# A change to a kernel

A Trainium2 kernel in raw Bass. Each change is traced through the code before it is run; then its result is given, and at the end why.

## The inputs

From the reference program:

~~~python
D_MODEL = 1024
BATCH = 1
SEQ = 256
DEPTH = 1
DEC_BATCH = 1
DEC_SEQ = 1024
PAST_LEN = 256
GRID_W = 64
EPS = 1e-6
D_FOURIER = 256
N_FOURIER_GROUPS = 4
D_FOURIER_GROUP = D_FOURIER // N_FOURIER_GROUPS
D_CONV = 256
CONV_WIDTH = 31
D_MLSTM = 512
N_HEADS_M = 4
HEAD_DIM_M = D_MLSTM // N_HEADS_M
N_DIRS = 2
CHUNK = 128
N_GATES = 2 * N_DIRS * N_HEADS_M
D_MIX = D_FOURIER + D_CONV + D_MLSTM
D_IN_PROJ = D_FOURIER + 2 * D_CONV + 4 * D_MLSTM + N_GATES
N_EXPERTS = 16
N_EXPERT_GROUPS = 4
EXPERTS_PER_GROUP = N_EXPERTS // N_EXPERT_GROUPS
TOP_K = 2
D_EXPERT = 256
N_MOD = 6
kernel_name = 'hybrid_fnet_conformer_mlstm_moe_diffusion_step'
~~~

The reference program's inputs, by name, type and shape:

~~~text
x_prompt: float32 [1, 256, 1024]
x_sample: float32 [1, 1024, 1024]
state_C: float32 [1, 1, 2, 4, 128, 128]
state_n: float32 [1, 1, 2, 4, 128]
state_m: float32 [1, 1, 2, 4]
c: float32 [1, 1024]
c_ctx: float32 [1024]
w_ada: float32 [1, 1024, 6144]
b_ada: float32 [1, 6144]
norm1_g: float32 [1, 1024]
norm2_g: float32 [1, 1024]
w_in: float32 [1, 1024, 2832]
w_fnet: float32 [1, 256, 256]
w_dw: float32 [1, 31, 256]
b_dw: float32 [1, 256]
conv_ln_g: float32 [1, 256]
conv_ln_b: float32 [1, 256]
w_pw: float32 [1, 256, 256]
b_gate: float32 [1, 16]
g_mh: float32 [1, 512]
w_out: float32 [1, 1024, 1024]
w_router: float32 [1024, 16]
b_router: float32 [16]
w_exp_gate: float32 [1, 16, 1024, 256]
w_exp_up: float32 [1, 16, 1024, 256]
w_exp_down: float32 [1, 16, 256, 1024]
final_g: float32 [1024]
~~~

## The kernel

This version passes the check below. Parts that the changes do not touch are left out, as marked.

~~~python
import numpy as np
import concourse.bass as bass
from concourse import mybir
from contextlib import ExitStack
F32 = mybir.dt.float32
F32R = mybir.dt.float32r
I32 = mybir.dt.int32
BF16 = mybir.dt.bfloat16
U32 = mybir.dt.uint32
ALU = mybir.AluOpType
ACT = mybir.ActivationFunctionType
AX = mybir.AxisListType
P = 128
D = 1024
KD = D // P
TP, TS = 256, 1024
T = TP + TS
NT = T // P
PT_TILES = TP // P
HT = T // 2
# ... lines 21 to 24 left out
FE = 256
TAPS, PAD = 31, 15
EPS = 1e-6
GRID_W = 64
NCH = 23
XA, CA, GT, QQ, KK, OO = 0, 2, 4, 6, 10, 14
NSLOT = 18
NADA = 48
ADA_FIRST = 16
ROWG = 36
NBLK = 36
SK = 4
WARM = 3
HK = 4
MORE = 4
LATE = 2
HELD = (7, 9)
LAG = 2
FILL = (0, 36, 48, 52)
NBMIN = 2 * T // P + 1
NEG = -1.0e30
C_CTX, C_C, C_G1, C_BDW, C_LNG, C_LNB, C_GMH, C_WDW = 0, 8, 16, 24, 26, 28, 30, 34
NROWS1 = C_WDW + 2 * TAPS
def program(nc, a, o):
    ctx = ExitStack()
    def sbuf(name, shape, dt=F32):
        return ctx.enter_context(nc.sbuf_tensor(name, shape, dt))
    def sem(name):
        return ctx.enter_context(nc.semaphore(name))
    with nc.sbuf_tensor("input_parts", [P, 8 * T], F32R) as input_parts, nc.sbuf_tensor("weight_parts", [P, 4 * D], F32R) as weight_parts:
# ... lines 55 to 60 left out
    with nc.sbuf_tensor("expert_parts", [P, 8 * T + 4 * D], F32R) as expert_parts:
        gate_home = [[expert_parts[:, i * 4 * D:i * 4 * D + 2 * D] for i in range(2)], [expert_parts[:, 8 * D:10 * D]]]
        down_home = [[expert_parts[:, c * D:(c + 2) * D] for c in cs] for cs in ((2, 6), (10, 12))]
        yparts = expert_parts[:, 10 * D:14 * D].rearrange("p (v b c) -> p v b c", v=2, b=LATE)
    RA = sbuf("RA", [P, 8 * T])
    RS = sbuf("RS", [P, 4 * D])
    with nc.sbuf_tensor("slot_parts", [P, NSLOT * T], F32R) as slot_parts:
        aTl = slot_parts[:, 19 * D:19 * D + 2 * FE].rearrange("p (b j t) -> p b j t", b=2, j=2)
    RB = sbuf("RB", [P, NSLOT * T])
    with nc.sbuf_tensor("row_of_slot", [P, 5 * D], F32R) as row_of_slot:
        owner = row_of_slot[:, 0:LATE * T].rearrange("p (b t) -> p b t", b=LATE)
        gate_home[1].append(row_of_slot[:, 0:2 * D])
        xl0 = LATE * T
        xTl = row_of_slot[:, xl0:xl0 + 2 * SK * P].rearrange("p (b k t) -> p b k t", b=2, k=SK)
        aTh = row_of_slot[:, xl0 + 2 * SK * P:xl0 + 2 * SK * P + 2 * FE].rearrange("p (b j t) -> p b j t", b=2, j=2)
        heads_lo = row_of_slot[:, 0:2 * D].rearrange("p (k n) -> p k n", k=2)
        headp = row_of_slot[:, 4 * D:5 * D].rearrange("p (b v k t) -> p b v k t", b=2, v=2, k=2)
    RC = sbuf("RC", [P, NT * NH * (HD + 1)])
    with nc.sbuf_tensor("heads_weight", [P, 4 * D], F32R) as heads_weight:
        heads_hi = heads_weight[:, :].rearrange("p (s b n) -> p s b n", s=2, b=2)[:, :, 0]
        xTh = heads_weight[:, 2 * D:4 * D].rearrange("p (b k t) -> p b k t", b=2, k=KD)[:, :, 0:SK]
# ... lines 82 to 87 stand in the diff
    gsum4 = sbuf("gsum4", [P, NE])
    gsel = gsum4[:, 0:2]
    ident = sbuf("ident", [P, P])
    colv = sbuf("colv", [P, NROWS1])
    bada = sbuf("bada", [P, ADA_FIRST])
    mod = sbuf("mod", [P, 2, ADA_FIRST])
    silc = sbuf("silc", [P, KD, 2])
# ... lines 95 to 109 left out
    raw = RW[:, :].rearrange("p (r k n) -> p r k n", r=4, k=KD)
    LI = RE[0:ROWG, 0:T]
    LF = RE[0:ROWG, T:2 * T]
    fbuf = RE[:, 2 * T:3 * T].rearrange("p (b t) -> p b t", b=2)
# ... lines 114 to 121 left out
    rows_w = ident[:, :].bitcast(BF16)
    ADA_HOME = ((RA, 0), (RA, 5), (RA, 1), (RA, 6), (RA, 2), (RA, 7), (RW, 2), (RW, 3),
# ... lines 124 to 137 left out
    psum = ctx.enter_context(nc.psum_tensor("psum", [P, 8, 512], F32))
    row1 = RE[:, 0:ADA_FIRST * P]
    MROWS = [(64, 0, 0, 16), (96, 0, 16, 32)]
    ROWS64, ROWS96 = 16 * P, 16 * P
    def modrow(b):
        part, place, c0, c1 = MROWS[b]
        return RE[part:part + 2, place * P:(place + c1 - c0) * P]
# ... lines 145 to 166 left out
    bada0 = 8 * T - ROWS64
    assert fa <= bada0
    rowC = RE[0:ROWG, 2 * T:3 * T]
    rowD = RB[0:ROWG, GT * HT:(GT + 2) * HT]
    rowE = RC[0:ROWG, va:va + T]
    rowG = RC[0:ROWG, va + T:va + 2 * T]
# ... lines 173 to 180 left out
    ctso = RW[:, 2048:2048 + 6 * Q4].rearrange("p (g i k) -> p g i k", g=3, i=2)
    ones1 = sbuf("ones1", [P, 1])
    Hd = RA[:, :].rearrange("p (d t e) -> p d t e", d=2, t=NT)
    nmb = RW[:, 0:1024].rearrange("p (b h t) -> p b h t", b=2, h=NH)
    Dm = RW[:, 1024:2048].rearrange("p (b h t) -> p b h t", b=2, h=NH)
    St = RW[:, 2048:3072].rearrange("p (b h t) -> p b h t", b=2, h=NH)
    kw = RW[:, 3072:4096].rearrange("p (b h t) -> p b h t", b=2, h=NH)
    E1 = HD + 1
    Cst = RE[:, 0:4 * NH * E1].rearrange("p (c h e) -> p c h e", c=4, h=NH)
    nb = 4 * NH * E1
    t1b = RE[:, nb:nb + 2 * NH * E1].rearrange("p (b h e) -> p b h e", b=2, h=NH)
    numb = RE[:, nb + 2 * NH * E1:nb + 3 * NH * E1].rearrange("p (h e) -> p h e", h=NH)
# ... lines 193 to 197 left out
    A2 = RW[:, 0:2 * D].rearrange("p (s c) -> p s c", s=2)
    B2 = RW[:, 2 * D:4 * D].rearrange("p (s c) -> p s c", s=2)
# ... lines 200 to 206 left out
    h2 = RE[:, 0:2 * D].rearrange("p (b c) -> p b c", b=2)
    WE = KD * 2 * FE + 2 * D
# ... lines 209 to 227 left out
    idxS = maskb[:, 0:NBLK].bitcast(U32)
    idxsc = sbuf("idxsc", [P, 2, 1], U32)
    wslot, ofprompt = maskf[:, 0:NBLK], maskf[:, NBLK:2 * NBLK]
    idxU = maskb[:, NBLK:2 * NBLK + 1].bitcast(U32)
    idxc = sbuf("idxc", [P, 2, 1], U32)
    eidI = sbuf("eidI", [P, NBLK], I32)
    offI = sbuf("offI", [P, NBLK], I32)
    endI = sbuf("endI", [P, NE], I32)
    listI = sbuf("listI", [P, NE], I32)
    trip = sbuf("trip", [P, 1], I32)
# ... lines 238 to 244 stand in the diff
    act_a = RB[:, mb + 2 * FE:mb + 4 * FE].rearrange("p (b f) -> p b f", b=2)
    assert mb + 4 * FE <= 19 * D and 19 * D + 2 * FE <= rb + 2 * D
    G_U = SK * 2 * FE
    D_U = KD * 2 * FE
    SPLIT0 = 2 * NCH + HK + NT - 1 + 2 + NT - MORE
    yb = RE[:, 0:2 * D].rearrange("p (b c) -> p b c", b=2)
    gmix, gmix_last = RC[:, 4 * D:5 * D], RE[:, 2 * D:3 * D]
    token = RE[:, 2 * D:2 * D + T]
    rowid = maskf[:, 2 * NBLK:3 * NBLK]
    SUM_BANK = (4, 6, 2, 0)
    HALF = (slice(0, 512), slice(512, D))
    xacc = RB[:, 0:NT * D].rearrange("p (t c) -> p t c", t=NT)
    sqb = RB[:, 10 * D:12 * D].rearrange("p (b c) -> p b c", b=2)
    outb = RB[:, 12 * D:15 * D].rearrange("p (b c) -> p b c", b=3)
    h2_dram = nc.dram_tensor("h2_scratch", (T, D), F32, kind="Internal").ap()
    acc_dram = nc.dram_tensor("acc_scratch", (T + P, D), F32, kind="Internal").ap()
    modrow_dram = nc.dram_tensor("modrow_scratch", (2, 32 * P), F32, kind="Internal").ap()
# ... lines 262 to 284 left out
    route_ok = sem("route_ok")
    w_full = sem("w_full")
    idx_ok = sem("idx_ok")
    xg_full = [sem("xg_full0"), sem("xg_full1")]
    xt_ps = sem("xt_ps")
    xt_ok = sem("xt_ok")
    xl_ok = sem("xl_ok")
# ... lines 292 to 331 left out
    whi_ok = sem("whi_ok")
    wlo_ok = sem("wlo_ok")
# ... lines 334 to 392 left out
    gm_dram = nc.dram_tensor("gm_scratch", (2, NH, T), F32, kind="Internal").ap()
# ... lines 394 to 404 left out
    NORM_Q = {t: q for q, t in enumerate(NORM_ORDER)}
    assert [t for _, t in DONE[:PT_TILES]] == NORM_ORDER[:PT_TILES]
    def due(n, lag):
        last = n == NU - 1
        return [q for q, (m, _) in enumerate(DONE) if m + lag == n or (last and m + lag > n)]
# ... lines 410 to 437 left out
    place = [2 * D, 0, 0]
    def scratch(n, r=0):
        reg = (RE, RS, RC)[r]
        place[r] += n
        return reg[:, place[r] - n:place[r]]
    NTE = NT * NE
    score, selv, rank, hot1, hot2, taken, tmp16, cum = (scratch(NTE) for _ in range(8))
    gsum, grank, gbest = (scratch(NT * NGRP) for _ in range(3))
    counts, nblk, ends, total = (scratch(NE) for _ in range(4))
    wsum, eidf, blk0, third = scratch(NT), scratch(NBLK), scratch(NBLK), scratch(NBLK)
    BATCH = NT - 3
    free0 = 10 * HT + NX * D
    pairs_a = [RB[:, free0 + i * 4 * NE * BATCH:free0 + (i + 1) * 4 * NE * BATCH] for i in range(2)]
    pairs_b = [scratch(4 * NE * (NT - BATCH), 1) for _ in range(2)]
    N2, NB2 = 2 * NT, 2 * BATCH
    big = scratch(max(N2 * NE, NBLK * 15, 2 * NE * NE), 1)
    inblk = scratch(NT * NBLK, 1).bitcast(BF16).rearrange("p (n b) -> p n b", b=NBLK)
    offhot_late = scratch((NT - BATCH) * P, 2).bitcast(BF16).rearrange("p (n o) -> p n o", o=P)
    offhot_batch = RA[:, 8 * D:8 * D + BATCH * P].bitcast(BF16).rearrange("p (n o) -> p n o", o=P)
    blkhot = scratch(2 * NT * NBLK, 2).bitcast(BF16).rearrange("p (n v b) -> p n v b", v=2, b=NBLK)
    blkw = scratch(3 * NT * NBLK, 2).bitcast(BF16).rearrange("p (n v b) -> p n v b", v=3, b=NBLK)
    wpart = scratch(3 * NT, 2).bitcast(BF16).rearrange("p (v n) -> p v n", v=3)
    wrest, padrow = scratch(2 * NT, 2), scratch(NBLK, 2)
    assert place[0] <= 3 * T and place[1] <= 4 * D and place[2] <= 4 * D
    first_hot = 2 * D + 3 * NTE
    hot12 = RE[:, first_hot:first_hot + 2 * NTE].rearrange("p (j t e) -> p t j e", j=2, e=NE)
    gfree = gcol[:, :, :, :, :].rearrange("p q t d h -> p (q t d h)")
    place_in, base_of, full_of, offs = (gfree[:, i * N2:(i + 1) * N2] for i in range(4))
    passed = gfree[:, 4 * N2:4 * N2 + NB2 * (NT - 1)].rearrange("p (n b) -> p n b", b=NT - 1)
    picked = pairs_a[0][:, 0:2 * BATCH * NE]
    def offhot(q):
        return offhot_batch[:, q] if q < NB2 else offhot_late[:, q - NB2]
    X1_ALL = 2 * NT + 2
    SUMS = {t: X1_ALL + 1 + sum(q not in HELD for q in range(t)) for t in range(NT) if t not in HELD}
    O_ALL = NT + 1
    def summed_rows(t):
        b = SUM_BANK[t % 4]
        return psum[:, b:b + 2, :]
# ... lines 476 to 479 left out
    def _(sp):
# ... lines 481 to 488 left out
        for h in range(2):
            n0 = h * NCH
            def load_proj(n, r, c, free):
                sp.wait_ge(wlo_ok, free)
                src = a["w_in"][c] if isinstance(c, int) else a["w_in"][bass.ds(c, 1)].rearrange("a p k n -> (a p) k n")
                sp.dma_start(raw[:, r], src).then_inc(raw_full[r], 16)
            def load_ada(i, r):
                sp.wait_ge(ada_used, i + (ADA_FIRST - 1))
                src = a["w_late"][i] if isinstance(i, int) else a["w_late"][bass.ds(i, 1)].rearrange("a p n -> (a p) n")
                sp.dma_start(RW[:, r * D:(r + 1) * D], src).then_inc(raw_full[r], 16)
            if h == 0:
# ... lines 500 to 502 left out
                sp.dma_start(RW[:, 2 * D:3 * D], a["w_late"][0]).then_inc(raw_full[2], 16)
# ... lines 504 to 507 left out
            if h == 0:
                sp.dma_start(RW[:, 3 * D:4 * D], a["w_late"][1]).then_inc(raw_full[3], 16)
# ... lines 510 to 548 left out
        sp.wait_ge(wlo_ok, 2 * NCH)
# ... lines 550 to 596 left out
        def store_h2(t):
            sp.wait_ge(h2_ok, 2 * (t + 1) + (1 if t == NT - 1 else 0))
            sp.dma_start(h2_dram[t * P:(t + 1) * P], h2[:, t % 2]).then_inc(h2_out[t % 2], 16)
            sp.dma_start(acc_dram[t * P:(t + 1) * P], x1[:, t % 2]).then_inc(h2_out[t % 2], 16)
        WP = WE // WPART
        def load_part(r, src, q):
            sp.dma_start(wexp[:, r * WE + q * WP:r * WE + (q + 1) * WP], src[:, q * WP:(q + 1) * WP]).then_inc(w_full, 16)
# ... lines 604 to 632 left out
        sp.wait_ge(wlo_ok, SPLIT0)
# ... lines 634 to 641 left out
        sp.wait_ge(route_ok, 5)
        sp.wait_ge(xg_full[0], 16)
        sp.wait_ge(xg_full[1], 16)
        def listed(n):
            e = sp.value_load(listI[0:1, n], min_val=0, max_val=NE - 1)
            return a["w_exp"][bass.ds(e, 1)].rearrange("a p n -> (a p) n")
        load_expert(2, listed(slice(2, 3)), 16 * WPART * 2)
        with sp.Fori(1, NE // 3) as i:
            for r in range(3):
                done = sp.value_load(endI[0:1, bass.ds(i * 3 + (r - 3), 1)], min_val=1, max_val=NBLK)
                src = listed(bass.ds(i * 3 + r, 1))
                sp.wait_ge(w_full, i * (48 * WPART) + 16 * WPART * r)
                sp.wait_ge(gu_ps, done)
                sp.wait_ge(wlo_ok, done * 3 + SPLIT0)
                load_expert(r, src, None)
        done = sp.value_load(endI[0:1, NE - 4:NE - 3], min_val=1, max_val=NBLK)
        src = listed(slice(NE - 1, NE))
        sp.wait_ge(gu_ps, done)
        sp.wait_ge(wlo_ok, done * 3 + SPLIT0)
        load_expert(0, src, 16 * WPART * (NE - 1))
        pairs = sp.value_load(tripm[0:1, 0:1], min_val=1, max_val=NBLK // 2 - 2)
        sp.wait_ge(out_done, 16 * 6)
        sp.wait_ge(route_ok, 6)
        sp.wait_ge(tok_ps, 2)
        sp.dma_start(token, a["token"].partition_broadcast(P)).then_inc(tab_in, 16)
        sp.wait_ge(w_full, 16 * WPART * NE)
        sp.wait_ge(onehot, 4 + LATE)
        sp.wait_ge(added, pairs * 32 + 16 * (3 - LATE))
        for t in range(NT):
            sp.dma_start(xacc[:, t], acc_dram[t * P:(t + 1) * P]).then_inc(x_in[t], 16)
        for t in range(NT):
            sp.wait_ge(o_ok, t + 1)
            dst = o[0][0, t * P:(t + 1) * P] if t < PT_TILES else o[1][0, (t - PT_TILES) * P:(t - PT_TILES + 1) * P]
# ... lines 675 to 683 left out
    def _(gp):
        nc.gpsimd.memset(ident[:, :], 0.0).then_inc(ident_ok, 1)
        gp.wait_ge(ident_ok, 1)
        gp.affine_select(out=ident[:, :], in_=ident[:, :], compare_op=ALU.not_equal, fill=1.0, base=0,
# ... lines 688 to 720 left out
        for p0, n in ((64, ROWS64), (96, ROWS96)):
            rows = RE[p0:p0 + 2, 0:n]
# ... lines 723 to 729 left out
        for n, (c, d, t) in enumerate(UNITS):
# ... lines 731 to 751 left out
            gp.wait_ge(rstd_ok, 2 * n - 1)
            nc.gpsimd.tensor_tensor(ss[:, 2, col:col + 1], ss[:, 1, col:col + 1], mhalf[:, 0:1], ALU.pow).then_inc(rstd_ok, 1)
        for t in (2, 3):
            head_rms(t)
        for t in range(NT):
            root(NT + t + 1, t)
# ... lines 758 to 764 stand in the diff
            gp.wait_ge(h2_out[b], STORED)
        for r in range(2):
            nc.gpsimd.tensor_copy(idxc[:, r], idxU[:, r:r + 1]).then_inc(idx_ok, 1)
        for r in range(2):
            gp.wait_ge(idx_ok, r + 1)
            fetch(r)
        gp.wait_ge(xg_full[0], 16)
        nc.gpsimd.tensor_copy(idxc[:, 0], idxU[:, 2:3]).then_inc(idx_ok, 1)
        def add_rows(r, n, following):
# ... lines 774 to 778 left out
            nc.gpsimd.indirect_dma_start(acc_dram, bass.IndirectOffsetOnAxis(ap=idxsc[:, r], axis=0), yb[:, r], None,
                                         compute_op=ALU.add).then_inc(added, 16)
        def refill(i, j):
            gp.wait_ge(xt_ps, i * 2 + (j + 1))
# ... lines 783 to 785 left out
            nc.gpsimd.tensor_copy(idxc[:, 1 - j], idxU[:, col:col + 1] if isinstance(col, int) else idxU[:, bass.ds(col, 1)])\
# ... lines 787 to 790 left out
        gp.wait_ge(route_ok, 6)
        nc.gpsimd.tensor_copy(idxsc[:, 0], idxS[:, 0:1]).then_inc(idxs_ok, 1)
        pairs = gp.value_load(tripm[0:1, 1:2], min_val=1, max_val=NBLK // 2 - 3)
# ... lines 794 to 796 left out
        with gp.Fori(0, pairs) as i:
            for j in range(2):
                refill(i + 2, j)
                add_rows(j, i * 2 + (2 + j), bass.ds(i * 2 + (3 + j), 1))
        for j in range(3 - LATE):
            add_rows(j % 2, pairs * 2 + (2 + j), bass.ds(pairs * 2 + (3 + j), 1))
# ... lines 803 to 805 left out
    def _(act):
        def h2_transposed(t, banks=(0, 1)):
            cols = h2T(t).rearrange("p (b k) t -> p b (k t)", b=2)
            act.wait_ge(h2tr_ps, t + 1)
            if t < NT - 1:
                nc.scalar.activation(cols, psum[:, 4:6, :], ACT.Copy).then_inc(h2T_ok, 1)
                return
            for b in banks:
                act.wait_ge(h2tr_ps, NT + b)
                nc.scalar.activation(cols[:, b], psum[:, 4 + b, :], ACT.Copy).then_inc(h2T_ok, 1)
        def logits_part(t):
            act.wait_ge(lpart_ps, t + 1)
            nc.scalar.activation(part[t % 2][:, :], psum[:, 6 if t < BATCH else 7, 256:256 + P], ACT.Copy).then_inc(lpart_ok, 1)
# ... lines 819 to 827 left out
        def row_high(b, written):
            for g in range(2):
                act.wait_ge(yb_ok, written + g)
                nc.scalar.activation(yparts[:, 0, b, HALF[g]], yb[:, (b + LATE - 1) % 2, HALF[g]], ACT.Copy).then_inc(yhi_ok, 1)
# ... lines 832 to 845 left out
        def first_rows(k):
            act.wait_ge(ada_used, 2 * (k + 1))
            rows = row1[:, 2 * k * P:2 * (k + 1) * P]
            nc.scalar.activation(rows, psum[:, 2 + k % 2, 0:2 * P], ACT.Copy).then_inc(ada_ev, 1)
# ... lines 850 to 855 left out
        def late_rows_out(h):
            act.wait_ge(ada_used, ADA_FIRST + 16 * (h + 1))
            for g in range(PASS):
                nc.scalar.activation(modrow(h)[:, g * 512:(g + 1) * 512], psum[32 * g:32 * g + 2, ADA_BANK, :], ACT.Copy).then_inc(ada_ev, 1)
# ... lines 860 to 876 left out
        def evac_chunk(n1, bank, dst):
            act.wait_ge(cm_ps, n1)
            nc.scalar.activation(dst, psum[:, bank:bank + 2, 0:GW], ACT.Copy).then_inc(cm_ev, 1)
# ... lines 880 to 883 left out
        def high(r, full, free):
# ... lines 885 to 887 left out
            nc.scalar.activation(spl[:, r, 0], raw[:, r], ACT.Copy).then_inc(whi_ok, 1)
# ... lines 889 to 891 left out
        for h in range(2):
            n0 = h * NCH
            if h == 0:
# ... lines 895 to 899 left out
                act.dma_start(acc_dram[T:T + P], RC[:, 4 * D:5 * D]).then_inc(zero_out, 16)
# ... lines 901 to 909 left out
            nc.scalar.activation(LF[:, cols].rearrange("p (g t) -> p g t", g=2),
                                 psum[64:64 + ROWG, bank:bank + 2, 0:GW], ACT.Copy).then_inc(cm_ev, 1)
# ... lines 912 to 950 left out
            for i in range(HTILES):
# ... lines 952 to 955 left out
                nc.scalar.activation(vaug[:, h * HTILES + i, :, 0:HD], psum[:, VBANK[h][i], :].rearrange("p (j e) -> p j e", e=HD),
                                     ACT.Copy).then_inc(v_ok, 1)
# ... lines 958 to 995 left out
        for j in range(2):
            nc.scalar.activation(wfc[:, j].rearrange("p v c -> p (v c)"), psum[:, 4 + j, :], ACT.Copy).then_inc(ab_ok, 1)
# ... lines 998 to 1009 left out
        nc.scalar.activation(ABp[:, :, :].rearrange("p v c -> p (v c)"), psum[:, 2, :], ACT.Copy).then_inc(ab_ok, 1)
        conv_silu(0)
        act.wait_ge(ab_ps, AB_X)
        nc.scalar.activation(ABx, psum[0:2, 0, 0:NG], ACT.Copy).then_inc(ab_ok, 1)
        for g in range(4):
            act.wait_ge(ab_ps, AB_X + g + 1)
            nc.scalar.activation(AB[:, g].rearrange("p i c -> p (i c)"), psum[:, 4 + g, :], ACT.Copy).then_inc(ab_ok, 1)
        conv_silu(1)
        act.wait_ge(yt_ps, 1)
        nc.scalar.activation(pcos_p[:, :, :], psum[:, 1, 0:2 * (P + 1)].rearrange("p (j k) -> p j k", j=2), ACT.Copy).then_inc(yt_ok, 1)
        act.wait_ge(yt_ps, 2)
        nc.scalar.activation(pcos[:, :, Q4 + 1:2 * Q4 + 1], psum[:, 2:4, 0:Q4], ACT.Copy).then_inc(yt_ok, 1)
        act.wait_ge(yt_ps, 3)
        nc.scalar.activation(pcos[:, :, 0:Q4 + 1], psum[:, 4:6, 0:Q4 + 1], ACT.Copy).then_inc(yt_ok, 1)
# ... lines 1024 to 1032 left out
        for h in range(2):
            act.wait_ge(pw_ps, h + 1)
            for j in range(2):
                b = 4 * h + 2 * j
                nc.scalar.activation(PT[:, h, CA + j].rearrange("p (g t) -> p g t", g=2), psum[:, b:b + 2, 0:GW], ACT.Copy)\
                    .then_inc(pw_ok, 1)
        def keys(n):
# ... lines 1040 to 1043 left out
            for hd in range(NH):
                nc.scalar.activation(kw[:, n % 2, hd], psum[:, 1, hd * P:(hd + 1) * P], ACT.Copy,
# ... lines 1046 to 1055 left out
        for n, (c, d, t) in enumerate(UNITS):
# ... lines 1057 to 1059 left out
            for hd in range(NH):
                nc.scalar.activation(t1b[:, n % 2, hd], psum[:, 4 + hd // 2, (hd % 2) * E1:(hd % 2 + 1) * E1], ACT.Copy,
# ... lines 1062 to 1070 left out
        def mix_high(t):
# ... lines 1072 to 1074 left out
            nc.scalar.activation(mixp[:, 0], PT[:, h, 0:HK, cols], ACT.Copy).then_inc(whi_ok, 1)
        def heads_high(t):
            h, cols = tile_cols(t)
            if t == MORE:
                act.wait_ge(mod_ok, 2 * KD + 2)
                act.wait_ge(h2_ok, 2 * PT_TILES)
                for k in range(2):
                    nc.scalar.activation(heads_hi[:, k], wout(HK + k), ACT.Copy).then_inc(whi_ok, 1)
            act.wait_ge(mix_ok, NH * t + 2)
            nc.scalar.activation(headp[:, t % 2, 0], PT[:, h, QQ:QQ + 2, cols], ACT.Copy).then_inc(whi_ok, 1)
# ... lines 1085 to 1090 left out
        for k in range(HK):
            nc.scalar.activation(wout_hi[:, k], wout(k), ACT.Copy).then_inc(whi_ok, 1)
        head_squares(3)
        for t in range(NT):
# ... lines 1095 to 1104 left out
            if t + 2 < NT:
                mix_high(t + 2)
                if t + 2 >= MORE:
                    heads_high(t + 2)
            h2_transposed(t, (1,))
            logits_part(t)
            if t + 4 < NT:
# ... lines 1112 to 1117 stand in the diff
            act.wait_ge(xt_ps, n)
            nc.scalar.activation(xT[:, r, SK:KD].rearrange("p k t -> p (k t)"), xbanks[:, SK * P:D], ACT.Copy)
            nc.scalar.activation(xTh[:, r].rearrange("p k t -> p (k t)"), xbanks[:, 0:SK * P], ACT.Copy).then_inc(xt_ok, 1)
        def a_high(r, n):
            act.wait_ge(at_ps, n)
            nc.scalar.activation(aTh[:, r].rearrange("p j t -> p (j t)"), psum[:, 6, 0:2 * P], ACT.Copy).then_inc(ah_ok, 1)
        def gate_high(r, blk, read):
            need = act.value_load(eidI[0:1, blk], min_val=16 * WPART, max_val=16 * WPART * NE)
            off = act.value_load(offI[0:1, blk], min_val=0, max_val=2 * WE)
            act.wait_ge(w_full, need)
            if read is not None:
                act.wait_ge(gu_ps, read)
            nc.scalar.activation(gate_home[r][0], wexp[:, bass.ds(off, G_U)], ACT.Copy).then_inc(whi_ok, 1)
        def down_high(r, blk, read):
            need = act.value_load(eidI[0:1, blk], min_val=16 * WPART, max_val=16 * WPART * NE)
            off = act.value_load(offI[0:1, blk], min_val=0, max_val=2 * WE)
            act.wait_ge(w_full, need)
            if read is not None:
                act.wait_ge(dn_ps, read)
            for j in range(2):
                nc.scalar.activation(down_home[r][0][:, j * D:(j + 1) * D], wexp[:, bass.ds(off + (D_U + j * D), D)], ACT.Copy)\
                    .then_inc(whi_ok, 1)
        def gate_silu(r, n):
            act.wait_ge(gu_ps, n)
            nc.scalar.activation(act_g[:, r], psum[:, r, 0:FE], ACT.Silu).then_inc(sg_ok, 1)
# ... lines 1143 to 1148 left out
        act.wait_ge(route_ok, 4)
        pairs = act.value_load(tripm[0:1, 0:1], min_val=1, max_val=NBLK // 2 - 2)
# ... lines 1151 to 1154 left out
        with act.Fori(0, pairs) as i:
            for j in range(2):
# ... lines 1157 to 1159 left out
                down_high(r, bass.ds(i * 2 + (1 + j), 1), i * 2 + (1 + j))
                gate_silu(r, i * 2 + (2 + j))
                gate_high(j, bass.ds(i * 2 + (2 + j), 1), i * 2 + (1 + j))
        n = pairs * 2 + 1
        a_high(0, n)
        x_chan(0, n + 2)
        down_high(1, bass.ds(n, 1), n)
        gate_silu(1, n + 1)
        gate_high(0, bass.ds(n + 1, 1), n)
        a_high(1, n + 1)
        x_chan(1, n + 3)
        down_high(0, bass.ds(n + 1, 1), n + 1)
# ... lines 1172 to 1178 left out
    def _(pe):
# ... lines 1180 to 1185 left out
        nc.tensor.transpose(psum[:, 7, 0:NROWS1], rows1[:, :], ident[0:NROWS1, 0:NROWS1])
        nc.tensor.transpose(psum[:, 7, NROWS1:NROWS1 + ADA_FIRST], rows2[:, :], ident[0:ADA_FIRST, 0:ADA_FIRST]).then_inc(cols_ps, 1)
# ... lines 1188 to 1214 left out
        for h in range(2):
            n0 = h * NCH
            def input_transposes(k, h=h):
# ... lines 1218 to 1225 left out
                for i in range(HTILES):
                    bank, col = (4, i) if i < 2 else (5, i - 2)
                    last = nc.tensor.transpose(psum[:, 2 * (k % 2) + bank, col * P:(col + 1) * P],
                                               xntile(h * HTILES + i)[:, k * P:(k + 1) * P], ident[:, :])
# ... lines 1230 to 1238 left out
            def chunk(r, split, ev):
                pe.wait_ge(wlo_ok, split)
# ... lines 1241 to 1245 left out
            def last_chunk(r, split, ev):
                pe.wait_ge(wlo_ok, split)
# ... lines 1248 to 1259 left out
            if h == 0:
# ... lines 1261 to 1264 left out
                for k in range(KD):
# ... lines 1266 to 1270 left out
                    if k == 0:
                        pe.wait_ge(wlo_ok, 1)
                    first_block(k)
            else:
                pe.wait_ge(wlo_ok, n0 + 1)
# ... lines 1276 to 1296 left out
            def v_piece(c):
                n = n0 + V0 + c
                r = n % 2
                pe.wait_ge(wlo_ok, n + 1)
# ... lines 1301 to 1321 left out
        def mm(out, lhsT, rhs, start=True, stop=True, **kw_):
            return nc.tensor.matmul(out, lhsT, rhs, start=start, stop=stop, **kw_)
# ... lines 1324 to 1472 left out
        def part_logits(t):
# ... lines 1474 to 1476 left out
            for k in range(KD):
# ... lines 1478 to 1480 left out
                last = mm(psum[g:g + 32, 6 if t < BATCH else 7, 256:256 + P], wr[:, k], h2T(t)[:, k], k < 4, k >= 4)
            last.then_inc(lpart_ps, 1)
        def logits(t):
            pe.wait_ge(lpart_ok, t + 1)
            mm(psum[:, 6 if t < BATCH else 7, t * NE:(t + 1) * NE], part[t % 2][:, :], gsum4[:, :]).then_inc(lg_ps, 1)
        MIX = (0, 1, 2, 3, QQ, QQ + 1, QQ + 2, QQ + 3)
        pe.wait_ge(wo_in, 16 * 4)
        def positions_of(t0, t1, out):
            e = slice(t0 * NE, t1 * NE)
            mm(out, upper, taken[:, e], True, False)
            return mm(out, onesd[:, :], cum[:, e], False, True)
        for t in range(NT):
# ... lines 1493 to 1495 left out
            for g, k in [(g, k) for g in range(2) for k in range(KD)] if t == NT - 1 else [(None, k) for k in range(KD)]:
# ... lines 1497 to 1515 left out
                if k < HK and t >= 1 and g != 1:
                    pe.wait_ge(wlo_ok, wout_split(k) if t == 1 else mix_split(t))
                if k == HK and t >= MORE and g != 1:
                    pe.wait_ge(wlo_ok, heads_split(t))
# ... lines 1520 to 1525 left out
                for half in range(2) if g is None else (g,):
                    out, c = psum[:, 2 * (t % 2) + half, :], slice(half * 512, (half + 1) * 512)
                    if parts:
                        mm(out, parts[0], parts[2][:, c], k == 0, False)
                        mm(out, parts[0], parts[3][:, c], False, False)
                    else:
                        last = mm(out, PT[:, h, MIX[k], cols], wout(k)[:, c], k == 0, k == KD - 1)
                if parts:
                    for half in range(2) if g is None else (g,):
                        last = mm(psum[:, 2 * (t % 2) + half, :], parts[1], parts[2][:, half * 512:(half + 1) * 512], False, False)
# ... lines 1536 to 1546 left out
        mm(psum[:, 0, 0:NE], onesd[:, :], shift_row[:, :]).then_inc(shift_ok, 1)
# ... lines 1548 to 1554 left out
        mm(psum[:, 1, 0:NE], onesd[:, :], total).then_inc(pos_ps, 1)
        def per_slot(rhs, bank, n, ready):
            pe.wait_ge(onehot, ready)
            for q in range(N2):
                last = mm(psum[:, bank, 0:n * NBLK], offhot(q), rhs[:, q], q == 0, q == N2 - 1)
            last.then_inc(tok_ps, 1)
        pe.wait_ge(x1_ok, X1_ALL)
        warm(FILL[2], 3)
        per_slot(blkhot, 2, 2, 3)
        warm(FILL[3], 3)
        def x_trans(r, full, read):
            pe.wait_ge(xg_full[r], full)
            if read is not None:
# ... lines 1568 to 1574 stand in the diff
            off = pe.value_load(offI[0:1, blk], min_val=0, max_val=2 * WE)
            pe.wait_ge(w_full, need)
            pe.wait_ge(xt_ok, have)
            for k in range(SK, KD):
                mm(psum[:, r, :], xT[:, r, k], wexp[:, bass.ds(off + k * 2 * FE, 2 * FE)], k == SK, False)
            if between is not None:
                between()
            pe.wait_ge(xl_ok, have)
            pe.wait_ge(wlo_ok, split)
            for k in range(SK):
                for xp, v in ((xTh, 0), (xTl, 0), (xTh, 1)):
                    last = mm(psum[:, r, :], xp[:, r, k], gate_home[r][v][:, k * 2 * FE:(k + 1) * 2 * FE], False,
                              k == SK - 1 and v == 1)
            last.then_inc(gu_ps, 1)
            return off
        def a_trans(r, n):
            pe.wait_ge(a_ok, n)
            for j in range(2):
                last = nc.tensor.transpose(psum[:, 6, j * P:(j + 1) * P], act_a[:, r, j * P:(j + 1) * P], ident[:, :])
            last.then_inc(at_ps, 1)
        def last_down(r, n, split):
            pe.wait_ge(ah_ok, n)
            pe.wait_ge(wlo_ok, split)
            for ap, v in ((aTh, 0), (aTh, 1), (aTl, 0)):
                if ap is aTl:
                    pe.wait_ge(at_ok, n)
                for g in range(2):
                    for j in range(2):
                        c = j * D + g * 512
                        last = mm(psum[:, g, :], ap[:, r, j], down_home[r][v][:, c:c + 512], ap is aTh and v == 0 and j == 0, ap is aTl and j == 1)
            last.then_inc(dn_ps, 1)
        def down(r, n, split, bank=2):
# ... lines 1607 to 1610 left out
            pe.wait_ge(wlo_ok, split)
            for g in range(2):
                for j in range(2):
                    c = j * D + g * 512
                    for ap, v in ((aTh, 0), (aTl, 0), (aTh, 1)):
                        last = mm(psum[:, bank + g, :], ap[:, r, j], down_home[r][v][:, c:c + 512], j == 0 and ap is aTh and v == 0,
# ... lines 1617 to 1619 left out
        pe.wait_ge(route_ok, 3)
        gate_up(0, slice(0, 1), 1, SPLIT0 + 1, lambda: x_trans(1, 16, 1))
        pe.wait_ge(route_ok, 4)
        pairs = pe.value_load(trip[0:1, 0:1], min_val=1, max_val=NBLK // 2 - 1)
        per_slot(blkw, 3, 3, 4)
        with pe.Fori(0, pairs) as i:
            for j in range(2):
                a_trans(j, i * 2 + (1 + j))
                x_trans(j, i * 16 + 32, i * 2 + (2 + j))
                gate_up(1 - j, bass.ds(i * 2 + (1 + j), 1), i * 2 + (2 + j), i * 6 + (SPLIT0 + 4 + 3 * j))
                down(j, i * 2 + (1 + j), i * 6 + (SPLIT0 + 3 + 3 * j))
        a_trans(0, pairs * 2 + 1)
        last_down(0, pairs * 2 + 1, pairs * 6 + (SPLIT0 + 3))
        def held_rows(t):
            pe.wait_ge(x_in[t], 64 if t == NT - 1 else 48)
            for g in range(2):
                mm(summed_rows(t)[:, g], ident[:, :], xacc[:, t, g * 512:(g + 1) * 512], True, False)
        def late_rows(t, b):
            for g in range(2):
                pe.wait_ge(yhi_ok, 2 * b + g + 1)
                pe.wait_ge(ylo_ok, 2 * b + g + 1)
                for v in range(2):
                    last = mm(summed_rows(t)[:, g], owner[:, b, t * P:(t + 1) * P], yparts[:, v, b, g * 512:(g + 1) * 512],
# ... lines 1643 to 1645 left out
        pe.wait_ge(xt_ok, pairs * 2 + 2)
# ... lines 1647 to 1660 left out
    def _(dve):
        nc.vector.memset(psum[:, 2:4, :], 0.0).then_inc(wcol_ok, 1)
        dve.wait_ge(ident_ok, 2)
        nc.vector.tensor_reduce(gsum4[:, :], ident[:, :].rearrange("p (j q) -> p q j", j=4)[:, 0:NE, :], AX.X, ALU.add).then_inc(wcol_ok, 1)
# ... lines 1665 to 1714 left out
        def low(n0, n1):
            for n in range(n0, n1):
                r = n % 2
                dve.wait_ge(whi_ok, n + 1)
                nc.vector.tensor_tensor(spl[:, r, 1], raw[:, r], spl[:, r, 0].bitcast(F32), ALU.subtract).then_inc(wlo_ok, 1)
# ... lines 1720 to 1767 left out
        def gate_forward():
# ... lines 1769 to 1776 left out
            nc.vector.tensor_tensor(ch(rowD[fw, :]), ch(rowE[fw, :]), per(mlast, fw, 0, T), ALU.subtract).then_inc(gout, 1)
        def gate_backward(c0, c1):
# ... lines 1779 to 1781 left out
            nc.vector.tensor_tensor(ch(rev(rowW)), per(mprev, bk, c0, c1), ch(rowF[bk, c0:c1]), ALU.subtract).then_inc(gout, 1)
            nc.vector.tensor_tensor(ch(rev(rowD)), ch(rowE[bk, c0:c1]), per(mlast, bk, c0, c1), ALU.subtract).then_inc(gout, 1)
        def gate_first():
            link(nc.vector.memset(rowW, 0.0))
            nc.vector.tensor_tensor(ch(rowW[fw, :]), per(mprev, fw, 0, T), ch(rowF[fw, :]), ALU.subtract).then_inc(gout, 1)
# ... lines 1787 to 1881 left out
        for h in range(2):
# ... lines 1883 to 1885 left out
            for j in range(2):
                x = PT[:, h, CA + j].rearrange("p (g t) -> p g t", g=2)
                nc.vector.tensor_tensor(x, x, psum[:, 4 + 2 * h:6 + 2 * h, 0:GW], ALU.subtract).then_inc(cen_ok, 1)
# ... lines 1889 to 1922 left out
        nc.vector.tensor_tensor(xap[:, :, 1:P], pcos_p[:, :, 1:P], sin_p, ALU.subtract).then_inc(fn_ok, 1)
# ... lines 1924 to 1931 left out
        for r, (c, sn) in enumerate(((even, sin_even), (odd, sin_odd))):
            nc.vector.tensor_tensor(xa0[:, :, r:SPAN0:2], c[:, :, 0:h0], sn[:, :, 0:h0], ALU.subtract).then_inc(fn_ok, 1)
            nc.vector.tensor_tensor(xa1[:, :, r:P:2], c[:, :, h0:Q4], sn[:, :, h0:Q4], ALU.subtract).then_inc(fn_ok, 1)
# ... lines 1935 to 1971 left out
        def mix_low(t):
            h, cols = tile_cols(t)
            dve.wait_ge(whi_ok, mix_split(t))
            nc.vector.tensor_tensor(mixp[:, 1], PT[:, h, 0:HK, cols], mixp[:, 0].bitcast(F32), ALU.subtract).then_inc(wlo_ok, 1)
        def heads_low(t):
            h, cols = tile_cols(t)
            if t == MORE:
                dve.wait_ge(half_ps, MORE + 1)
                dve.wait_ge(whi_ok, heads_split(t) - 1)
                for k in range(2):
                    nc.vector.tensor_tensor(heads_lo[:, k], wout(HK + k), heads_hi[:, k].bitcast(F32), ALU.subtract).then_inc(wlo_ok, 1)
            dve.wait_ge(whi_ok, heads_split(t))
            nc.vector.tensor_tensor(headp[:, t % 2, 1], PT[:, h, QQ:QQ + 2, cols], headp[:, t % 2, 0].bitcast(F32), ALU.subtract).then_inc(wlo_ok, 1)
# ... lines 1985 to 1988 left out
        for k in range(HK):
# ... lines 1990 to 1992 left out
            dve.wait_ge(whi_ok, wout_split(k))
            nc.vector.tensor_tensor(wout_lo[:, k], wout(k), wout_hi[:, k].bitcast(F32), ALU.subtract).then_inc(wlo_ok, 1)
# ... lines 1995 to 2120 left out
        last = NT - 1
# ... lines 2122 to 2134 left out
        then(nc.vector.tensor_tensor(wsum, wtok[:, :, 0], wtok[:, :, 1], ALU.add))
        then(nc.vector.reciprocal(wsum, wsum))
        then(nc.vector.tensor_tensor(wtok[:, :, :], wtok[:, :, :], wsum.unsqueeze(2).broadcast_to([P, NT, 2]), ALU.mult))
# ... lines 2138 to 2144 left out
        then(nc.vector.tensor_tensor(counts, ends, nblk, ALU.subtract))
# ... lines 2146 to 2149 left out
        then(nc.vector.tensor_tensor(inblk, base_of.unsqueeze(2).broadcast_to([P, N2, NBLK]),
                                     iota[:, 0:NBLK].unsqueeze(1).broadcast_to([P, N2, NBLK]), ALU.is_equal))
        nc.vector.tensor_scalar(blkhot[:, :, 0], inblk, gfree[:, 6 * N2 + 60:6 * N2 + 61], None, ALU.mult)
        nc.vector.tensor_tensor(blkhot[:, :, 1].rearrange("p (t j) b -> p t j b", j=2), inblk.rearrange("p (t j) b -> p t j b", j=2),
                                iota[:, 0:NT].unsqueeze(2).unsqueeze(3).broadcast_to([P, NT, 2, NBLK]), ALU.mult).then_inc(onehot, 1)
        ee = big[:, 0:NBLK * 15].rearrange("p (b e) -> p b e", e=15)
        then(nc.vector.tensor_tensor(ee, ends[:, 0:15].unsqueeze(1).broadcast_to([P, NBLK, 15]),
                                     iota[:, 0:NBLK].unsqueeze(2).broadcast_to([P, NBLK, 15]), ALU.is_le))
# ... lines 2158 to 2160 left out
        then(nc.vector.tensor_scalar(blk0, psum[:, 2, 0:NBLK], -1.0, 0.0, ALU.add, ALU.max))
        nc.vector.memset(idxU[:, NBLK:NBLK + 1], 0).then_inc(route_ok, 1)
        nc.vector.scalar_tensor_tensor(idxU[:, 0:NBLK], psum[:, 2, NBLK:2 * NBLK], float(P), blk0, ALU.mult, ALU.add).then_inc(route_ok, 1)
        then(nc.vector.tensor_tensor(ee, ee, counts[:, 0:15].unsqueeze(1).broadcast_to([P, NBLK, 15]), ALU.mult))
        then(nc.vector.tensor_reduce(eidf, ee, AX.X, ALU.add))
        then(nc.vector.tensor_scalar(third, eidf, 1.0, None, ALU.add))
        then(nc.vector.tensor_scalar(eidI[:, :], third, 16.0 * WPART, None, ALU.mult))
        m5 = big[:, 0:NBLK * 5].rearrange("p (b m) -> p b m", m=5)
        then(nc.vector.tensor_tensor(m5, eidf.unsqueeze(2).broadcast_to([P, NBLK, 5]),
                                     iota[:, 3:16:3].unsqueeze(1).broadcast_to([P, NBLK, 5]), ALU.is_ge))
        then(nc.vector.tensor_reduce(third, m5, AX.X, ALU.add))
        then(nc.vector.scalar_tensor_tensor(eidf, third, -3.0, eidf, ALU.mult, ALU.add))
        then(nc.vector.tensor_scalar(offI[:, :], eidf, float(WE), None, ALU.mult))
        nc.vector.nop().then_inc(route_ok, 1)
        then(nc.vector.tensor_scalar(eidf[:, 0:17], iota[:, 1:35:2], ends[:, 15:16], None, ALU.is_lt))
        then(nc.vector.tensor_reduce(gsum[:, 0:1], eidf[:, 0:17], AX.X, ALU.add))
# ... lines 2177 to 2179 left out
        nc.vector.memset(eidf[:, 0:1], 0.0).then_inc(dn_ps, 1)
        nc.vector.nop().then_inc(route_ok, 1)
# ... lines 2182 to 2195 left out
        nc.vector.nop().then_inc(route_ok, 1)
        def slot_weights():
            w20 = wtok[:, :, :].rearrange("p t j -> p (t j)")
            then(nc.vector.tensor_copy(wpart[:, 0], w20))
            then(nc.vector.tensor_tensor(wrest, w20, wpart[:, 0], ALU.subtract))
            then(nc.vector.tensor_copy(wpart[:, 1], wrest))
            then(nc.vector.tensor_tensor(wpart[:, 2], wrest, wpart[:, 1], ALU.subtract))
            for v in range(3):
                last = nc.vector.tensor_tensor(blkw[:, :, v], inblk, wpart[:, v].unsqueeze(2).broadcast_to([P, N2, NBLK]), ALU.mult)
            last.then_inc(onehot, 1)
        def slot_rows():
            then(nc.vector.tensor_scalar(wsum[:, 0:1], tokid[:, 0:1], float(T), None, ALU.add))
            then(nc.vector.scalar_tensor_tensor(eidf, psum[:, 2, NBLK:2 * NBLK], float(P), blk0, ALU.mult, ALU.add))
            then(nc.vector.tensor_scalar(ofprompt[:, :], eidf, float(TP), None, ALU.is_lt))
            then(nc.vector.tensor_scalar(padrow, psum[:, 2, 0:NBLK], 0.0, wsum[:, 0:1], ALU.is_equal, ALU.mult))
            nc.vector.tensor_tensor(rowid, eidf, padrow, ALU.add)
            nc.vector.tensor_tensor(idxS[:, :], eidf, padrow, ALU.add).then_inc(route_ok, 1)
        def gate_difference():
            dve.wait_ge(rows_b, 16 * 6)
            then(nc.vector.tensor_tensor(ga2[:, 0], ga2[:, 0], ga2[:, 1], ALU.subtract))
        def slot_weights_in():
            dve.wait_ge(tok_ps, 2)
            then(nc.vector.tensor_copy(wslot[:, :], psum[:, 3, 0:NBLK]))
            then(nc.vector.tensor_tensor(wslot[:, :], wslot[:, :], psum[:, 3, NBLK:2 * NBLK], ALU.add))
            ins = nc.vector.tensor_tensor(wslot[:, :], wslot[:, :], psum[:, 3, 2 * NBLK:3 * NBLK], ALU.add)
            ins.then_inc(yb_ok, 1)
        pairs = dve.value_load(tripm[0:1, 1:2], min_val=1, max_val=NBLK // 2 - 3)
        def product(r, n):
            dve.wait_ge(sg_ok, n)
            nc.vector.tensor_tensor(act_a[:, r], act_g[:, r], psum[:, r, FE:2 * FE], ALU.mult).then_inc(a_ok, 1)
        def a_low(r, n):
            dve.wait_ge(ah_ok, n)
            nc.vector.tensor_tensor(aTl[:, r].rearrange("p j t -> p (j t)"), psum[:, 6, 0:2 * P],
                                    aTh[:, r].rearrange("p j t -> p (j t)"), ALU.subtract).then_inc(at_ok, 1)
        def x_low(r, n):
            dve.wait_ge(xt_ok, n)
            nc.vector.tensor_tensor(xTl[:, r].rearrange("p k t -> p (k t)"), psum[:, 4, 0:SK * P],
                                    xTh[:, r].rearrange("p k t -> p (k t)"), ALU.subtract).then_inc(xl_ok, 1)
        def gate_low(r, blk, split):
            off = dve.value_load(offI[0:1, blk], min_val=0, max_val=2 * WE)
            dve.wait_ge(whi_ok, split)
            nc.vector.tensor_tensor(gate_home[r][1], wexp[:, bass.ds(off, G_U)], gate_home[r][0], ALU.subtract)\
                .then_inc(wlo_ok, 1)
        def down_low(r, blk, split):
            off = dve.value_load(offI[0:1, blk], min_val=0, max_val=2 * WE)
            for j in range(2):
                dve.wait_ge(whi_ok, split + j)
                c = slice(j * D, (j + 1) * D)
                nc.vector.tensor_tensor(down_home[r][1][:, c], wexp[:, bass.ds(off + (D_U + j * D), D)], down_home[r][0][:, c], ALU.subtract)\
                    .then_inc(wlo_ok, 1)
        def gate_rows(n, col, dst, before):
            dve.wait_ge(yb_ok, before)
# ... lines 2248 to 2277 left out
        with dve.Fori(0, pairs) as i:
            for j in range(2):
                a_low(j, i * 2 + (3 + j))
                x_low(j, i * 2 + (5 + j))
                down_low(1 - j, bass.ds(i * 2 + (3 + j), 1), i * 6 + (SPLIT0 + 11 + 3 * j))
                product(1 - j, i * 2 + (4 + j))
                out_rows(j, i * 2 + (2 + j), bass.ds(i * 2 + (2 + j), 1))
                gate_low(j, bass.ds(i * 2 + (4 + j), 1), i * 6 + (SPLIT0 + 13 + 3 * j))
        n = pairs * 2 + 2
        a_low(0, n + 1)
        x_low(0, n + 3)
        down_low(1, bass.ds(n + 1, 1), pairs * 6 + (SPLIT0 + 11))
        product(1, n + 2)
        out_rows(0, n, bass.ds(n, 1))
        gate_low(0, bass.ds(n + 2, 1), pairs * 6 + (SPLIT0 + 13))
        a_low(1, n + 2)
        down_low(0, bass.ds(n + 2, 1), pairs * 6 + (SPLIT0 + 14))
        def slot_owner(b):
            c = n + (3 + b - LATE)
            nc.vector.tensor_scalar(owner[:, b], token, rowid[:, bass.ds(c, 1)], None, ALU.is_equal).then_inc(onehot, 1)
        def row_low(b):
            for g in range(2):
                dve.wait_ge(yhi_ok, 2 * b + g + 1)
                nc.vector.tensor_tensor(yparts[:, 1, b, HALF[g]], yb[:, (b + LATE - 1) % 2, HALF[g]], yparts[:, 0, b, HALF[g]].bitcast(F32),
                                        ALU.subtract).then_inc(ylo_ok, 1)
# ... lines 2303 to 2311 left out
        gate_rows(n + 1, bass.ds(n + 1, 1), gmix, n + 2)
# ... lines 2313 to 2315 left out
        gate_rows(n + 2, bass.ds(n + 2, 1), gmix_last, n + 2)
        a_low(0, n + 3)
        late_scaled(1, n + 1, bass.ds(n + 1, 1), 2, gmix)
        row_low(0)
        late_scaled(0, n + 2, bass.ds(n + 2, 1), 0, gmix_last)
# ... lines 2321 to 2439 left out
~~~

## The check

Each version is built for the chip and then run in the instruction-level simulator with its race detector on. The run must end, and the outputs must be finite and agree with the reference within bounds. A version can fail by a data race, a semaphore race, a deadlock, NaN or inf, wrong values, a read of memory that it has not written, or a refusal by the build. The simulator fills memory that was never written with NaN and refuses most reads of bytes that still belong to an earlier tile.

## Change 1, to the kernel above

~~~diff
--- before.py
+++ after.py
@@ -82,6 +82,8 @@
     RW = sbuf("RW", [P, 4 * D])
     RE = sbuf("RE", [P, 3 * T])
     rows1_ = sbuf("rows1", [P, P])
+    with nc.sbuf_tensor("ident_r", [P, P], F32R) as ident_r:
+        pass
     rows2_ = sbuf("rows2", [P, P])
     rows1, rows2 = rows1_[0:NROWS1, :], rows2_[0:ADA_FIRST, :]
     part = (rows1_, rows2_)
@@ -238,7 +240,7 @@
     tripm = sbuf("tripm", [P, 2], I32)
     WPART = 6
     wexp = RB[:, 0:3 * WE]
-    xg = RW[:, 0:2 * D].rearrange("p (b c) -> p b c", b=2)
+    xg = heads_weight[:, 0:2 * D].rearrange("p (b c) -> p b c", b=2)
     xT = RW[:, 2 * D:4 * D].rearrange("p (b k t) -> p b k t", b=2, k=KD)
     mb = 3 * WE
     act_g = RB[:, mb:mb + 2 * FE].rearrange("p (b f) -> p b f", b=2)
@@ -758,7 +760,7 @@
             if t + 4 < NT:
                 head_rms(t + 4)
         def fetch(r):
-            nc.gpsimd.indirect_dma_start(xg[:, r], None, h2_dram, bass.IndirectOffsetOnAxis(ap=idxc[:, r], axis=0))\
+            nc.gpsimd.indirect_dma_start(xg[:, r], None, h2_dram.bitcast(F32R), bass.IndirectOffsetOnAxis(ap=idxc[:, r], axis=0))\
                 .then_inc(xg_full[r], 16)
         gp.wait_ge(route_ok, 2)
         for b in range(2):
@@ -1112,6 +1114,8 @@
                 head_squares(t + 4)
         act.wait_ge(shift_ok, 21)
         nc.scalar.activation(score[:, BATCH * NE:], psum[:, 7, BATCH * NE:NTE], ACT.Sigmoid).then_inc(sig_ok, 1)
+        act.wait_ge(route_ok, 2)
+        nc.scalar.activation(ident_r[:, :], ident[:, :], ACT.Copy)
         act.wait_ge(route_ok, 3)
         xbanks = psum[:, 4:6, :].rearrange("p b c -> p (b c)")
         def x_chan(r, n):
@@ -1568,7 +1572,7 @@
                 pe.wait_ge(xt_ok, read)
                 pe.wait_ge(xl_ok, read)
             for k in range(KD):
-                last = nc.tensor.transpose(psum[:, 4 + k // 4, (k % 4) * P:(k % 4 + 1) * P], xg[:, r, k * P:(k + 1) * P], ident[:, :])
+                last = nc.tensor.transpose(psum[:, 4 + k // 4, (k % 4) * P:(k % 4 + 1) * P].bitcast(F32R), xg[:, r, k * P:(k + 1) * P], ident_r[:, :])
             last.then_inc(xt_ps, 1)
         def gate_up(r, blk, have, split, between=None):
             need = pe.value_load(eidI[0:1, blk], min_val=16 * WPART, max_val=16 * WPART * NE)
~~~

### Trace

1. Hunks in order.
   - Hunk 1 opens `ident_r`, [P, P] F32R, in a `with` whose body is `pass`, between `rows1_` and `rows2_`.
   - Hunk 2 moves the name of `xg` from `RW` (F32) to `heads_weight[:, 0:2 * D]` (F32R).
   - Hunk 3 has `fetch` read `h2_dram.bitcast(F32R)`, still incrementing `xg_full[r]` by 16.
   - Hunk 4 adds on the ACT queue `act.wait_ge(route_ok, 2)` and a Copy from `ident` to `ident_r`, with no increment.
   - Hunk 5 makes the transposes in `x_trans` read `ident_r` and `xg` as F32R, into banks 4 and 5 viewed as F32R.

2. Where does `ident_r` lie? Its context closes before `rows2_ = sbuf("rows2", [P, P])`. Both take 512 bytes per partition, so `rows2_` takes the same place, just as `RB` takes the place of `slot_parts`. Net growth is zero. The bytes therefore also serve as `rows2` and `part[1]`.

3. Does the Copy overwrite live data of `part[1]`? `logits_part(t)` writes `part[t % 2]`, last at t = 9, which is `rows2_`. PE reads it in `logits(9)`, whose matmul increments `lg_ps`. Routing then uses those logits. The first two `route_ok` increments follow DVE's read of `psum[:, 2, ...]`, which `per_slot(blkhot, 2, 2, 3)` produced later on PE. TensorE matmuls complete in program order, so `route_ok >= 2` places the read of `part[1]` before the Copy. The early transpose of `rows2` is older still. This overwrite is ordered.

4. Does `xg` keep its bytes? `heads_weight` has 4*D fp32-sized elements, and its context ends just before `RW = sbuf("RW", [P, 4 * D])`. So `heads_weight[:, 0:2*D]` names the bytes of `RW[:, 0:2*D]`. `xTh` stays in columns 2D..4D. Each row of `xg` is still D elements, 8 blocks of 128. The address and the waits that protect it are unchanged.

5. Is the gather legal? It is issued from GpSimd. The Trainium skill's DMA page says that a float32r source is read as float32, so a float32r destination casts, and that a cast needs SWDGE; this is SWDGE. If the cast rounds, `xTl = psum - xTh` loses the low half of x. The printed lines do not give the size of that loss or the check's bound, so it remains a lesser doubt.

6. Are the transpose operands legal? `xg` and `ident_r` are both F32R in SBUF, and the output is a 4-byte PSUM view of the same dtype. Eight 128-column blocks fill banks 4 and 5, four per bank. The ACT Copy writes 128 x 128 F32R in SBUF, a form that `gate_high` also uses. No operand rule on the PSUM or TensorE page forbids this.

7. Who orders the write of `ident_r` before its first read? PE's `gate_up(0, slice(0, 1), 1, ...)` waits for `xt_ok >= 1`. Only `x_chan` gives that, after `xt_ps >= 1`, which only `x_trans` gives. So the first `x_trans`, for r = 0, must stand in the omitted lines before `pe.wait_ge(route_ok, 3)`. It waits for `xg_full[0]`, and it cannot wait for `xt_ok` 1, which its own completion leads to.

8. Follow `xg_full[0]` backwards. GpSimd waits for `route_ok` 2, both `h2_out` counts and `idx_ok`, then issues `fetch(0)`; the DMA completion gives 16. `route_ok` is raised by DVE. None of these comes from ACT after its Copy. ACT reaches the Copy from the same `route_ok >= 2`, so the two branches run side by side: ACT writes `ident_r`, while GpSimd fetches and PE transposes.

9. Could a neighbouring ACT increment carry the order? The sigmoid's `sig_ok` increment is before the Copy. The Copy has no `then_inc`. After it come `act.wait_ge(route_ok, 3)` and function definitions. The first `xt_ok` increment waits for `xt_ps` 1, so it comes after PE's first read. A `whi_ok` from `gate_high` could reach PE through `wlo_ok`, but that wait is inside `gate_up`, after the first `x_trans`. The omitted first call is untouched by the diff, and in the printed lines ACT signals nothing for it between Copy and transpose.

10. Later trips: `x_trans(1, 16, 1)` waits for `xt_ok` 1, raised by ACT after the Copy and after `x_chan(0, 1)` on its FIFO queue. Loop trips j = 0 and 1 wait for higher counts. Those reads of `ident_r` are ordered; only the first block's eight transposes are exposed.

11. The gather probably takes longer than the short Copy, so values may well come out right in time. That latency is not an ordering. ACT's write and PE's read of `ident_r` have no semaphore path between them, and a detector based on ordering should report it on every schedule. The F32R rounding ranks behind it, since it would show only in the outputs. The forecast is a data race on `ident_r` at the first `x_trans`.

Verdict before the run: it fails with a data race (chance of passing: 13 in 100).

### Result

The version failed with a data race.

~~~text
RaceCondition: Single-core race (core 0)
READ(ident_r) without proper synchronization with prior op WRITE(ident_r) which is Activation instruction #546, but this READ is only synchronized with Activation instructions through #545.
Prior Instruction I-2307 : ACT Activation wait:S[route_ok]>=2 out=[dt.float32r@ident_r_set:[[128, 128], [1, 128]]] in=[dt.float32@ident_set:[[128, 128], [1, 128]], 0, 1, 0] func=ActivationFunctionType.Copy 
Current Instruction I-6906 :  PE Matmult wait:S[xg_full0]>=16 out=[dt.float32r@psum_set+2048:[[4096, 128], [1, 128]]] in=[dt.float32r@ident_r_set:[[128, 128], [1, 128]], dt.float32r@heads_weight_set:[[4096, 128], [1, 128]]] start_tensor_calc=True stop_tensor_calc=True is_transpose=True tile_size=(128, 128) tile_position=(0, 0) 
~~~

## Trying a fix

Steps 7 to 9 found this fault. Activation instruction #546, I-2307, is the Copy into `ident_r`; I-6906 is a transpose in `x_trans` that waits only for `xg_full0` at 16. PE needs a count raised by that Copy; a separate semaphore leaves every existing count unchanged.

~~~diff
--- before.py
+++ after.py
@@ -292,4 +292,5 @@
     xt_ok = sem("xt_ok")
     xl_ok = sem("xl_ok")
+    identr_ok = sem("identr_ok")
     ah_ok = sem("ah_ok")
     gu_ps = sem("gu_ps")
@@ -1116,5 +1117,5 @@
         nc.scalar.activation(score[:, BATCH * NE:], psum[:, 7, BATCH * NE:NTE], ACT.Sigmoid).then_inc(sig_ok, 1)
         act.wait_ge(route_ok, 2)
-        nc.scalar.activation(ident_r[:, :], ident[:, :], ACT.Copy)
+        nc.scalar.activation(ident_r[:, :], ident[:, :], ACT.Copy).then_inc(identr_ok, 1)
         act.wait_ge(route_ok, 3)
         xbanks = psum[:, 4:6, :].rearrange("p b c -> p (b c)")
@@ -1567,4 +1568,5 @@
         per_slot(blkhot, 2, 2, 3)
         warm(FILL[3], 3)
+        pe.wait_ge(identr_ok, 1)
         def x_trans(r, full, read):
             pe.wait_ge(xg_full[r], full)
~~~

The new wait stands before every `x_trans`, so each read of `ident_r` follows the Copy. It should not deadlock: the Copy needs `route_ok` 2, which rests on `per_slot(blkhot, 2, 2, 3)`, already issued by PE above the wait. One more semaphore is used, likely within the 256 on the core, of which some are reserved. The larger risk is a fault the race hid: the gather into F32R may round x and push the outputs past the bound. Chance of passing: 66 in 100.

The patched version passed the check.

The run confirms that with `identr_ok` the version ends without a race and with outputs within the bounds; the patched version was not run on a chip. The patch cures the fault and keeps the whole change. It gives up the freedom of PE to start the first `x_trans` before the Copy has completed, which is the order needed. The first call of `x_trans` stands in left-out lines, and any other PE work between the new wait and that call is held back as well. The run does not measure any rounding of x.

## Why change 1 failed

The rule that decides the case is on the Trainium skill's architecture page: engines run in parallel and synchronize only through semaphores. A count that both engines' paths start from orders neither against the other. Before the change the transposes in `x_trans` read `ident`, which GpSimd writes at the start and which PE already reads in its earlier transposes.

On a chip the order is equally absent: the same page says that unsynced access to the same memory is a real hazard. The gather's fixed cost of about 2 µs probably exceeds the short Copy, so whether PE would read stale bytes is unclear and not run.

The trace in hindsight. The forecast was right. Steps 8 and 9 decided it: both branches start at `route_ok` 2, and ACT signals nothing to PE before the first transposes. Step 7 inferred the omitted first `x_trans` call, and the message's PE instruction confirms it. Step 9 also rested partly on omitted lines, and the message's limit of #545 settles that. Step 11's latency estimate was a guess and stays open. The rounding doubt in step 5 was left open by the first run, which stopped at the race. The patched version keeps the F32R gather and transposes and passes, so whatever rounding they bring stays within the check's bounds; its size is not shown. That run also reported no race on the place shared with `rows2_`, as step 3 expected.

To carry over. When a change adds a constant tile written by one engine and read by another, follow the reader's first wait back to that write. A shared earlier semaphore, or a later signal from the writer that itself waits for the reader, does not order the first read.
